# A change to a kernel

A Trainium2 kernel in Tile. Each change is traced through the code before it is run; then its result is given, and at the end why.

## The inputs

From the reference program:

~~~python
D_MODEL = 1024
BATCH = 1
SEQ = 512
DEPTH = 2
A_HEADS = 4
A_HEAD_DIM = 128
D_A = A_HEADS * A_HEAD_DIM
CHUNK = 128
B_GROUPS = 4
D_B = D_MODEL - D_A
B_CONV = 3
D_IN_AB = 2 * D_A + 3 * D_B
D_RNN = D_MODEL
LRU_HEADS = 8
LRU_HEAD_DIM = D_RNN // LRU_HEADS
C_CONV = 4
LRU_C = 8.0
N_GROUPS = 4
EXPERTS_PER_GROUP = 8
N_EXPERTS = N_GROUPS * EXPERTS_PER_GROUP
TOP_K = 2
D_EXPERT = 512
MOE_BLOCK = 128
N_EVEN = (DEPTH + 1) // 2
N_ODD = DEPTH // 2
EPS = 1e-6
kernel_name = "hybrid_gmlp_shortconv_rglru_hmoe"
_drawn_inputs = setup_inputs
def setup_inputs(seed: int = 0) -> dict:
    key = jax.random.key(seed)
    ks = jax.random.split(key, 26)
    def nrm(k, shape, scale):
        return jax.random.normal(k, shape, jnp.float32) * scale
    a8 = jax.random.uniform(ks[17], (N_ODD, D_RNN), jnp.float32, 0.9, 0.999)
    a_base = a8 ** (1.0 / LRU_C)
    c_lambda = jnp.log(a_base) - jnp.log1p(-a_base)
    return {
        "x": nrm(ks[0], (BATCH, SEQ, D_MODEL), 1.0),
        "norm_mix_g": 1.0 + nrm(ks[1], (DEPTH, D_MODEL), 0.05),
        "norm_ffn_g": 1.0 + nrm(ks[2], (DEPTH, D_MODEL), 0.05),
        "norm_final_g": 1.0 + nrm(ks[3], (D_MODEL,), 0.05),
        "ab_w_in": nrm(ks[4], (N_EVEN, D_MODEL, D_IN_AB), D_MODEL ** -0.5),
        "a_ln_g": 1.0 + nrm(ks[5], (N_EVEN, D_A), 0.05),
        "a_ws": nrm(ks[6], (N_EVEN, A_HEADS, CHUNK, CHUNK), CHUNK ** -0.5),
        "a_ws_b": 1.0 + nrm(ks[7], (N_EVEN, A_HEADS, CHUNK), 0.1),
        "b_conv_w": nrm(ks[8], (N_EVEN, B_CONV, D_B), B_CONV ** -0.5),
        "ab_w_out": nrm(ks[9], (N_EVEN, D_A + D_B, D_MODEL), (D_A + D_B) ** -0.5),
        "c_w_in": nrm(ks[10], (N_ODD, D_MODEL, 2 * D_RNN), D_MODEL ** -0.5),
        "c_conv_w": nrm(ks[11], (N_ODD, C_CONV, D_RNN), C_CONV ** -0.5),
        "c_conv_b": nrm(ks[12], (N_ODD, D_RNN), 0.01),
        "c_w_a": nrm(ks[13], (N_ODD, LRU_HEADS, LRU_HEAD_DIM, LRU_HEAD_DIM), LRU_HEAD_DIM ** -0.5),
        "c_b_a": nrm(ks[14], (N_ODD, D_RNN), 0.01),
        "c_w_x": nrm(ks[15], (N_ODD, LRU_HEADS, LRU_HEAD_DIM, LRU_HEAD_DIM), LRU_HEAD_DIM ** -0.5),
        "c_b_x": nrm(ks[16], (N_ODD, D_RNN), 0.01),
        "c_lambda": c_lambda,
        "c_w_out": nrm(ks[18], (N_ODD, D_RNN, D_MODEL), D_RNN ** -0.5),
        "moe_w_rg": nrm(ks[19], (DEPTH, D_MODEL, N_GROUPS), D_MODEL ** -0.5),
        "moe_b_rg": nrm(ks[20], (DEPTH, N_GROUPS), 0.01),
        "moe_w_re": nrm(ks[21], (DEPTH, D_MODEL, N_EXPERTS), D_MODEL ** -0.5),
        "moe_b_re": nrm(ks[22], (DEPTH, N_EXPERTS), 0.01),
        "moe_w_gate": nrm(ks[23], (DEPTH, N_EXPERTS, D_MODEL, D_EXPERT), D_MODEL ** -0.5),
        "moe_w_up": nrm(ks[24], (DEPTH, N_EXPERTS, D_MODEL, D_EXPERT), D_MODEL ** -0.5),
        "moe_w_down": nrm(ks[25], (DEPTH, N_EXPERTS, D_EXPERT, D_MODEL), D_EXPERT ** -0.5),
    }
def setup_inputs(seed=0):
    import zlib
    import numpy as np
    out = dict(_drawn_inputs(seed))
    spreads = {}
    factors = {'c_b_a': 31.624, 'c_b_x': 8.0, 'moe_b_rg': 6.356, 'moe_b_re': 3.293}
    for name, (base, spread) in spreads.items():
        noise = np.random.default_rng([zlib.crc32(name.encode()), seed]).standard_normal(out[name].shape)
        drawn = base * np.exp(spread * noise) if base else spread * noise
        out[name] = __import__('jax').numpy.asarray(drawn.astype(out[name].dtype))
    for name, factor in factors.items():
        out[name] = (out[name] * factor).astype(out[name].dtype)
    return out
~~~

## The kernel

This version passes the check below. Parts that the changes do not touch are left out, as marked.

~~~python
from collections import deque
from contextlib import ExitStack
import concourse.bass as bass
import concourse.tile as tile
from concourse import mybir
from concourse._compat import with_exitstack
F32 = mybir.dt.float32
F32R = mybir.dt.float32r
BF = mybir.dt.bfloat16
I32 = mybir.dt.int32
U32 = mybir.dt.uint32
AF = mybir.ActivationFunctionType
OP = mybir.AluOpType
AX = mybir.AxisListType
ENG = mybir.EngineType
P = 128
T = 512
NT = 4
D = 1024
NJ = 8
NE = 32
CAP = 64
NPAIR = NE // 2
NQ = NPAIR // 2
NOV = 16
NPT = NPAIR + NOV // 2
EPS = 1e-6
RING = 10
AHEAD = 2
FIRST = (0, 4, 1, 5, 2, 3, 6, 7)
WAKE = (18, 7, 9, 5, 3, 16, 4)
BIG = 1.0e6
LOW = -3.0e38
@with_exitstack
def hybrid_trunk(ctx: ExitStack, tc: tile.TileContext, x, norm_mix_g, norm_ffn_g, norm_final_g,
# ... lines 36 to 40 left out
    V, A, G, TE, SY = nc.vector, nc.scalar, nc.gpsimd, nc.tensor, nc.sync
    cons = ctx.enter_context(tc.tile_pool(name="cons", bufs=1))
    ringp = ctx.enter_context(tc.tile_pool(name="ring", bufs=RING))
    big = ctx.enter_context(tc.tile_pool(name="big", bufs=1))
    ps = ctx.enter_context(tc.tile_pool(name="ps", bufs=1, space=bass.MemoryType.PSUM))
    ctx.enter_context(tc.manual_schedule())
    def bank(i, name, shape=(P, 512), dtype=F32):
        return ps.tile(list(shape), dtype, tag=f"b{i}", name=name)
    def f(ap):
        return ap.bitcast(F32)
    stream = []
    def units(kind, u, src, slot="w"):
        n = src.shape[1] * src.shape[2] // 2048
        k = src.shape[1] // n
        for i in range(n):
            stream.append((kind, u, src[:, i * k:(i + 1) * k, :], slot))
    def moe_stream(l):
        slots = ["D1"] + ["w"] * RING + ["Q", "X"] + (["D0", "D1"] + ["w"] * RING) * (NPAIR + 1)
        n = 0
        for i in range(NPAIR):
            parts = [(w, NJ, t) for w in (moe_w_gate, moe_w_up) for t in range(4)]
            if i == 0:
                parts = [parts[k] for k in FIRST]
            for w, k, t in parts + [(moe_w_down, 4, t) for t in range(4)]:
                rows_of_both = w[l, 2 * i:2 * i + 2].rearrange("e (p j) f -> p e j f", j=k)
                stream.append(("moe", i, rows_of_both[:, :, t * k // 4:(t + 1) * k // 4, :], slots[n]))
                n += 1
    Y0 = (4, 5, 6, 7, 0, 1, 2, 3)
    Y1 = tuple(range(NJ))
    def blocks_of(w):
        return w.rearrange("(j p) f -> p j f", p=P)
# ... lines 72 to 78 left out
    for u in (2, 3, 0, 1):
        units("wi1", u, c_w3[:, :, u * 512:(u + 1) * 512])
        if u == 2:
            stream.append(("wax", 0, [w[0].rearrange("h i j -> i h j") for w in (c_w_a, c_w_x)], "C1"))
    for u in range(2):
        units("wo1", u, c_o3[:, :, u * 512:(u + 1) * 512])
    moe_stream(1)
    ring, aside = deque(), deque()
    pos = [0, 0]
    stop_at = [len(stream)]
    free = {"w": RING, "D0": 0, "D1": 1, "Q": 0, "X": 0, "C1": 0}
    def prefetch():
        while pos[0] < stop_at[0] and free[stream[pos[0]][3]]:
            _, _, src, slot = stream[pos[0]]
            pos[0] += 1
            free[slot] -= 1
            pool = ringp if slot == "w" else big
            if isinstance(src, list):
                t = pool.tile([P, len(src), src[0].shape[1], src[0].shape[2]], F32, tag=slot, name="w")
                for i, part in enumerate(src):
                    SY.dma_start(t[:, i], part)
            else:
                t = pool.tile([P, *src.shape[1:]], F32, tag={"X": "C1"}.get(slot, slot), name="w")
                SY.dma_start(t, src)
            if slot == "C1":
                aside.append(t)
            else:
                ring.append((t, slot))
    def take(kind, u):
        while stream[pos[1]][3] == "C1":
            pos[1] += 1
        k, v, _, _ = stream[pos[1]]
        assert (k, v) == (kind, u), (k, v, kind, u)
        pos[1] += 1
        t, slot = ring.popleft()
        used.append(slot)
        return t
    used = deque()
    def done(n=1):
        for _ in range(n):
            free[used.popleft()] += 1
        prefetch()
    bg = deque()
    def later(fn, cost=0.6, must=True):
        bg.append((fn, cost, must))
    def pump(budget):
        while bg and budget > 0:
            fn, cost, _ = bg.popleft()
            fn()
            budget -= cost
    def flush():
        while any(must for _, _, must in bg):
            bg.popleft()[0]()
    def buf(k, shape, name, dtype=F32):
        return big.tile([P, *shape], dtype, tag=f"q{k}", name=name)
    def four(t, name, dtype=F32, tag="Q"):
        four = big.tile([P, 4, t], dtype, tag=tag, name=name)
        return [four[:, k] for k in range(4)]
    def wake(b, n):
        o = bank(b, "wake", (P, P))
        for _ in range(n):
            TE.matmul(o, ident, ident, start=True, stop=True)
    rows0 = big.tile([NJ, P], F32, tag="K", name="rows0")
    SY.dma_start(rows0, norm_mix_g[0].rearrange("(m p) -> m p", p=P))
    xin = [big.tile([P, 2, D], F32, tag=f"C{i}", name="xin") for i in range(2)]
    x_t = x[0].rearrange("(c p) d -> p c d", p=P)
    for c in range(NT):
        SY.dma_start(xin[c // 2][:, c % 2, :], x_t[:, c, :])
    rows = cons.tile([P, P], F32, name="rows")
    V.memset(rows, 0.0)
    vecs = [(0, b_conv_w[0].rearrange("k (m p) -> (k m) p", p=P)),
            (12, a_ln_g[0].rearrange("(m p) -> m p", p=P)),
            (120, a_ws_b[0]),
            (88, norm_mix_g[1].rearrange("(m p) -> m p", p=P)),
            (96, norm_ffn_g.rearrange("l (m p) -> (l m) p", p=P)),
            (16, c_conv_w[0].rearrange("k (m p) -> (k m) p", p=P)),
            (48, c_conv_b[0].rearrange("(m p) -> m p", p=P)),
            (56, c_b_a[0].rearrange("(m p) -> m p", p=P)),
            (64, c_b_x[0].rearrange("(m p) -> m p", p=P)),
            (72, c_lambda[0].rearrange("(m p) -> m p", p=P)),
            (112, norm_final_g.rearrange("(m p) -> m p", p=P))]
    ji = big.tile([P, P], I32, tag="t21", name="ji")
    G.iota(ji, pattern=[[1, P]], base=0, channel_multiplier=-1)
    iota = cons.tile([P, 256], F32, name="iota")
    G.iota(iota, pattern=[[1, 256]], base=0, channel_multiplier=0, allow_small_or_imprecise_dtypes=True)
    pidx = cons.tile([P, NPT], F32, name="pidx")
    G.iota(pidx, pattern=[[P, NPT]], base=0, channel_multiplier=1, allow_small_or_imprecise_dtypes=True)
    prow = cons.tile([P, NPT + 1], F32, name="prow")
    G.iota(prow, pattern=[[P, NPT + 1]], base=0, channel_multiplier=0, allow_small_or_imprecise_dtypes=True)
    ident = cons.tile([P, P], F32, name="ident")
    V.tensor_scalar(ident, ji, 0.0, None, op0=OP.is_equal)
    one = cons.tile([P, 1], F32, name="one")
    V.memset(one, 1.0)
    dummy = cons.tile([P, 1], F32, name="dummy")
    def warm(func):
        A.activation(dummy, one, func)
    warm(AF.Sqrt)
    gcol = cons.tile([P, 2, NJ], F32, name="gcol")
    ws = big.tile([P, NT, P], F32, tag="t20", name="ws")
    wr = cons.tile([P, 2, NJ, 36], F32, name="wr")
    upper = cons.tile([P, P], BF, name="upper")
    ones = cons.tile([P, P], BF, name="ones")
    e64 = cons.tile([P, NE], BF, name="e64")
    lim = cons.tile([P, NE], F32, name="lim")
    rank4 = cons.tile([P, 4], F32, name="rank4")
    cols = cons.tile([P, P], F32, name="cols")
    bw = big.tile([P, NT, P], F32, tag="sm1", name="bw")
    wst = big.tile([P, NT, P], F32, tag="sm2", name="wst")
    lc = cons.tile([P, 2, 8], F32, name="lc")
    half = cons.tile([P, 16], F32, name="half")
    prefetch()
    for r, src in vecs:
        SY.dma_start(rows[r:r + src.shape[0], :], src)
    SY.dma_start(rows[124:126, 0:32], moe_b_re)
    SY.dma_start(rows[124:126, 32:36], moe_b_rg)
    SY.dma_start(ws, a_ws[0].rearrange("h t s -> t h s"))
    for l in range(2):
        SY.dma_start(wr[:, l, :, 0:32], blocks_of(moe_w_re[l]))
        SY.dma_start(wr[:, l, :, 32:36], blocks_of(moe_w_rg[l]))
    SY.dma_start(gcol, norm_ffn_g.rearrange("l (p j) -> p l j", j=NJ))
    def late_constants():
        G.affine_select(ws, ws, pattern=[[0, NT], [-1, P]], compare_op=OP.is_ge, fill=0.0, base=0,
                        channel_multiplier=1)
        V.tensor_scalar(upper, ji, 0.0, None, op0=OP.is_gt)
        V.memset(ones, 1.0)
        V.tensor_scalar(e64, iota[:, 0:NE], float(CAP), ident[:, 0:1], op0=OP.mult, op1=OP.mult)
        V.tensor_scalar(lim, iota[:, 0:NE], float(CAP), float(CAP), op0=OP.mult, op1=OP.add)
        V.tensor_scalar(rank4, iota[:, 0:4], -1.0, 4.0, op0=OP.mult, op1=OP.add)
# ... lines 207 to 222 left out
    def lambda_constants(part):
        if part == 0:
            lam["q"] = big.tile([P, 6, 8], F32, tag="lam", name="q")
        ab, ex, w, w2, acc, lo = (lam["q"][:, k] for k in range(6))
        v = cols[:, 72:80]
        if part == 0:
            V.tensor_scalar(ab, v, -1.0, None, op0=OP.mult)
            V.tensor_tensor(ab, ab, v, op=OP.min)
            A.activation(ex, ab, AF.Exp)
            warm(AF.Silu)
            V.tensor_scalar(half, cols[:, 56:72], 0.5, None, op0=OP.mult)
        elif part == 1:
            V.tensor_scalar(w, ex, 2.0, None, op0=OP.add)
            V.reciprocal(w, w)
# ... lines 237 to 239 left out
            for k in (15, 13, 11):
                V.scalar_tensor_tensor(acc, acc, 1.0 / k, w2, op0=OP.add, op1=OP.mult)
        else:
            for k in (9, 7, 5, 3):
                V.scalar_tensor_tensor(acc, acc, 1.0 / k, w2, op0=OP.add, op1=OP.mult)
            V.scalar_tensor_tensor(acc, acc, 1.0, w, op0=OP.add, op1=OP.mult)
            V.tensor_scalar(lo, v, 0.0, -2.0, op0=OP.min, op1=OP.mult)
            V.scalar_tensor_tensor(lc[:, 0], acc, 4.0, lo, op0=OP.mult, op1=OP.add)
            V.tensor_scalar(lc[:, 1], lc[:, 0], -2.0, None, op0=OP.mult)
    xT = big.tile([P, NJ, T], F32, tag="xres", name="xT")
    def gain_row(r, b0, tag):
        g = big.tile([P, D], F32, tag=tag, name="gain")
        for s in range(2):
            pg = bank(b0 + s, f"pg{s}")
            for i in range(4):
                TE.matmul(pg[:, i * P:(i + 1) * P],
                          ident[:, r + 4 * s + i:r + 4 * s + i + 1].to_broadcast([P, P]), rows,
                          start=True, stop=True)
            A.copy(g[:, s * 512:(s + 1) * 512], pg)
        return g
    def rstd_of(ss, n=NT):
        ms = big.tile([P, 3, n], F32, tag="ms", name="ms", bufs=4)
        V.tensor_scalar(ms[:, 0], ss, 1.0 / D, EPS, op0=OP.mult, op1=OP.add)
        return rsqrt(ms)
    def rsqrt(ms):
        y, t = ms[:, 2], ms[:, 1]
        A.activation(t, ms[:, 0], AF.Sqrt)
        V.reciprocal(y, t)
        V.tensor_tensor(t, y, y, op=OP.mult)
        V.scalar_tensor_tensor(t, t, -0.5, ms[:, 0], op0=OP.mult, op1=OP.mult)
        V.scalar_tensor_tensor(y, t, 1.5, y, op0=OP.add, op1=OP.mult)
        return y
    def square_sums(o, sq, first, last, chunks=range(NT)):
        for c in chunks:
            TE.matmul(o[:, c:c + 1], sq[:, c * P:(c + 1) * P], one, start=first and c == 0,
                      stop=last and c == NT - 1)
    class Normed:
        def __init__(self, rstd, gains, b):
            self.hh = big.tile([P, NJ, T], F32R, tag="A", name="hh")
            self.hl = big.tile([P, NJ, T], F32R, tag="B", name="hl")
            self.gains = gains
            self.row = bank(b, "prow")
            for c in range(NT):
                TE.transpose(self.row[:, c * P:(c + 1) * P], rstd[:, c:c + 1].to_broadcast([P, P]), ident)
            self.h = {}
        def make(self, j):
            if j < NJ:
                h = self.h[j] = buf(j % 2, (T,), "h")
                for o in (h,) if j else (self.hh[:, 0, :], h):
                    V.scalar_tensor_tensor(o, xT[:, j, :], self.gains[:, j:j + 1], self.row, op0=OP.mult, op1=OP.mult)
                if j:
                    A.copy(self.hh[:, j, :], h)
            if j:
                V.tensor_tensor(self.hl[:, j - 1, :], self.h[j - 1], f(self.hh)[:, j - 1, :], op=OP.subtract)
        def begin(self):
            wake(3, WAKE[4])
            self.make(0)
            self.make(1)
            for j in range(2, NJ + 1):
                later(lambda j=j: self.make(j), 2)
    def transposed_input():
        pt = bank(0, "pg0", (P, NJ))
        TE.transpose(pt, rows0, ident[0:NJ, 0:NJ])
        wake(7, WAKE[5])
        gains = cons.tile([P, NJ], F32, name="gains0")
        V.tensor_copy(gains, pt)
        ss = big.tile([P, NT], F32, tag="ss", name="ss")
        for c in range(NT):
            xc = xin[c // 2][:, c % 2, :]
            junk = big.tile([P, D], F32, tag="JK"[c % 2], name="junk")
            A.activation(junk, xc, AF.Square, accum_out=ss[:, c:c + 1])
            if c == NT - 1:
                rstd = rstd_of(ss)
            for s in range(2):
                pt = bank(1 + (2 * c + s) % 4, "pxt", (P, 4, P))
                for i in range(4):
                    TE.transpose(pt[:, i, :], xc[:, (4 * s + i) * P:(4 * s + i + 1) * P], ident)
                (A.copy if c == NT - 1 else V.tensor_copy)(xT[:, 4 * s:4 * s + 4, c * P:(c + 1) * P], pt)
        wake(7, WAKE[6])
        return Normed(rstd, gains, 5)
    par = [0]
    def split(w, lo):
        par[0] += 1
        shape = [P, *w.shape[1:]]
        wh = big.tile(shape, F32R, tag=f"w{par[0] % 2}", name="wh")
        wl = big.tile(shape, F32R, tag=f"w{par[0] % 2 + 2}", name="wl")
        A.copy(wh, w)
        lo.tensor_tensor(wl, w, f(wh), op=OP.subtract)
        return wh, wl
    first = {}
    def ahead(kind, u, lo=V):
        w = take(kind, u)
        first[kind, u] = w, split(w[:, 0, :], lo)
    def unit(kind, u, b0, step, budget=1.9, begin=lambda: None, lo=V, then=lambda: None):
        o = [bank(b0 + m, f"pu{m}") for m in range(4)]
        if (kind, u) not in first:
            ahead(kind, u, lo)
        w, nxt = first.pop((kind, u))
        begin()
        for j in range(NJ):
            wh, wl = nxt
            if j + 1 < NJ:
                if j % 4 == 3:
                    w = take(kind, u)
                nxt = split(w[:, (j + 1) % 4, :], lo)
            else:
                then()
            if j % 4 == 3:
                done()
            step(o, wh, wl, j, j == 0, j == NJ - 1)
            pump(budget)
        flush()
        return o
    def first_out(kind):
        w = take(kind, 0)
        first[kind, 0] = w, split(w[:, :, 0:P], V)
    def columns_of(n, low=1):
        def step(o, wh, wl, j, first, last):
            products = [(wh, n.hh), (wl, n.hh)]
            products.insert(low, (wh, n.hl))
            for i, (a, b) in enumerate(products):
                for m in range(4):
                    TE.matmul(o[m], a[:, m * P:(m + 1) * P], b[:, j, :], start=first and i == 0, stop=last and i == 2)
        return step
    def rows_of(n):
        def step(o, wh, wl, j, first, last):
            for i, (a, b) in enumerate(((n.hh, wh), (n.hl, wh), (n.hh, wl))):
                for c in range(NT):
                    TE.matmul(o[c], a[:, j, c * P:(c + 1) * P], b, start=first and i == 0, stop=last and i == 2)
        return step
    class Y:
        def __init__(self):
            self.parts = {}
        def part(self, tag, n, i):
            if tag not in self.parts:
                self.parts[tag] = big.tile([P, n, T], F32R, tag=tag, name="y")
            return self.parts[tag][:, i, :]
        def hi(self, j):
            return self.part(f"C{j // 4}", 4, j % 4)
        def lo(self, j):
            return self.part("D0", 4, j) if j < 4 else self.part("JK"[j // 2 - 2], 2, j % 2)
        def put(self, j, y, lo=V):
            A.copy(self.hi(j), y)
            lo.tensor_tensor(self.lo(j), y, f(self.hi(j)), op=OP.subtract)
    def mixer0():
        n = transposed_input()
        y = Y()
        step = columns_of(n)
        ahead("wi0", 3, G)
        o = unit("wi0", 3, 0, columns_of(n, 2), 2.0, n.begin, then=lambda: ahead("wi0", 4))
        late_constants()
        gc = [buf(m, (T,), "gc") for m in range(4)]
# ... lines 392 to 396 left out
        later(columns, 0.6)
        later(lambda: warm(AF.Gelu_apprx_tanh), 0.1)
        o = unit("wi0", 4, 4, step, then=lambda: ahead("wi0", 1))
        def conv(m, k):
            if k == 0:
                V.tensor_scalar(gc[m], z[m][:, 0:T], cols[:, m:m + 1], None, op0=OP.mult)
            else:
                V.scalar_tensor_tensor(gc[m], z[m][:, k:k + T], cols[:, 4 * k + m:4 * k + m + 1], gc[m],
                                       op0=OP.mult, op1=OP.add)
        for m in range(4):
            later(lambda m=m, o=o: V.tensor_tensor(z[m][:, 2:], o[m], gc[m], op=OP.mult))
        for m in range(4):
            for k in range(3):
                later(lambda m=m, k=k: conv(m, k))
        o = unit("wi0", 1, 0, rows_of(n), 2.4, then=lambda: ahead("wi0", 2))
        vn = four(T, "vn")
        st = big.tile([P, NT, 6], F32, tag="st", name="st")
        mv = big.tile([P, NT, 2], F32, tag="mv", name="mv")
        ms = big.tile([P, 3, NT], F32, tag="ms0", name="ms")
        def vstat(c, o=o):
            A.activation(vn[c], o[c], AF.Gelu_apprx_tanh)
            V.bn_stats(st[:, c, :], vn[c])
            V.bn_aggr(mv[:, c, :], st[:, c, :])
        def vnorm():
            V.tensor_scalar(ms[:, 0], mv[:, :, 1], 1.0, EPS, op0=OP.mult, op1=OP.add)
            r = rsqrt(ms)
            for c in range(NT):
                V.tensor_scalar(vn[c], vn[c], mv[:, c, 0:1], r[:, c:c + 1], op0=OP.subtract, op1=OP.mult)
            warm(AF.Gelu_apprx_tanh)
        for c in range(NT):
            later(lambda c=c: vstat(c), 0.7)
        later(vnorm, 1.9)
        o = unit("wi0", 2, 4, step, then=lambda: ahead("wi0", 0))
        mixed = []
        mx = {}
        def gate_b(m, o=o):
            V.tensor_tensor(gc[m], o[m], gc[m], op=OP.mult)
        def mix(m):
            mx[m] = bank(4 + m, f"mx{m}")
            for c in range(NT):
                TE.matmul(mx[m][:, c * P:(c + 1) * P], vn[c][:, m * P:(m + 1) * P], wst[:, m, :],
                          start=True, stop=True)
        def bias(m):
            if m == 0:
                mixed.extend(four(T, "mixed"))
            V.scalar_tensor_tensor(mixed[m].rearrange("p (c t) -> p c t", c=NT),
                                   mx[m].rearrange("p (c t) -> p c t", c=NT), cols[:, 12 + m:13 + m],
                                   bw[:, m:m + 1, :].to_broadcast([P, NT, P]), op0=OP.mult, op1=OP.add)
# ... lines 445 to 448 left out
        for m in range(4):
            later(lambda m=m: bias(m))
        for m in range(4):
            later(lambda m=m: y.put(4 + m, gc[m]))
        o = unit("wi0", 0, 0, step, then=lambda: first_out("wo0"))
        def gated(m, o=o):
            if m < 4:
                A.activation(o[m], o[m], AF.Gelu_apprx_tanh)
                V.tensor_tensor(mixed[m], o[m], mixed[m], op=OP.mult)
            if m:
                y.put(m - 1, mixed[m - 1])
        for m in range(5):
            later(lambda m=m: gated(m), 1.2)
        return y
    def mixer1(rstd):
        n = Normed(rstd, cols[:, 88:96], 4)
        y = Y()
        step = columns_of(n)
        tags = ("t20", "t21", "sm1", "sm2")
        wax = []
        def recurrence(h0, o):
            hs = range(h0, h0 + 4)
            if h0:
                d1 = big.tile([P, 4, T], F32, tag="D1", name="xc")
                xc = {h: d1[:, h - h0, :] for h in hs}
            else:
                jk = [big.tile([P, 2, T], F32, tag=t, name="xc") for t in "JK"]
                xc = {h: jk[h // 2][:, h % 2, :] for h in hs}
            tr, ti, tt, ths = {}, {}, {}, []
            def conv(h):
                m = h - h0
                A.activation(xc[h], o[m], AF.Identity, scale=cols[:, 40 + h:41 + h], bias=cols[:, 48 + h:49 + h])
                for k in (2, 1, 0):
                    d = 3 - k
                    V.scalar_tensor_tensor(xc[h][:, d:], o[m][:, :T - d], cols[:, 16 + 8 * k + h:17 + 8 * k + h],
                                           xc[h][:, d:], op0=OP.mult, op1=OP.add)
            def gates(h):
                if not wax:
                    wax.append(aside.popleft())
                for g, th in enumerate((tr, ti)):
                    pg = bank(h0 + (h - h0) // 2 * 2 + g, "pgate")
                    TE.matmul(pg, wax[0][:, g, h, :], xc[h], start=True, stop=True)
                    if (h - h0, g) == (2, 0):
                        ths.extend(four(T, "th"))
                    th[h] = ths[2 * (h - h0) + g - 4] if h - h0 > 1 else buf(2 * (h - h0) + g, (T,), "th")
                    A.activation(th[h], pg, AF.Tanh, scale=0.5, bias=half[:, 8 * g + h:8 * g + h + 1])
            def decay(h):
                tt[h] = big.tile([P, T], F32, tag=tags[h - h0], name="tt")
                A.activation(tt[h], tr[h], AF.Tanh, scale=lc[:, 0, h:h + 1], bias=lc[:, 0, h:h + 1])
                A.activation(tr[h], tr[h], AF.Exp, scale=lc[:, 1, h:h + 1], bias=lc[:, 1, h:h + 1])
                q = tr[h]
                V.tensor_scalar(q, q, 0.5, 0.5, op0=OP.mult, op1=OP.add)
                V.scalar_tensor_tensor(ti[h], ti[h], 1.0, xc[h], op0=OP.add, op1=OP.mult)
                V.scalar_tensor_tensor(xc[h], tt[h], 1.0, q, op0=OP.add, op1=OP.mult)
            def newton(h):
                q = tr[h]
                V.scalar_tensor_tensor(q, xc[h], 2.0, q, op0=OP.subtract, op1=OP.mult)
                V.tensor_tensor(ti[h], ti[h], q, op=OP.mult)
                V.tensor_scalar(q, q, -2.0, -1.0, op0=OP.mult, op1=OP.add)
            def roots():
                for h in hs:
                    A.activation(tt[h], tt[h], AF.Sqrt)
                warm(AF.Gelu_apprx_tanh if h0 else AF.Exp)
            def scan(h):
                V.scalar_tensor_tensor(ti[h], ti[h], -1.0, tt[h], op0=OP.mult, op1=OP.mult)
                V.tensor_tensor_scan(xc[h], tr[h], ti[h], 0.0, op0=OP.mult, op1=OP.add)
            return conv, gates, decay, newton, roots, scan, xc
        def gated(h, o, hs, lo=V):
            if h in hs:
                A.activation(o[h % 4], o[h % 4], AF.Gelu_apprx_tanh)
                V.tensor_tensor(hs[h], o[h % 4], hs[h], op=OP.mult)
            if h - 1 in hs:
                y.put(h - 1, hs[h - 1], lo)
        def queue(*slots):
            for slot in slots:
                for i, t in enumerate(slot):
                    later(lambda t=t: t[0](*t[1:]), 1 if i + 1 == len(slot) else 0)
        o = unit("wi1", 2, 0, columns_of(n, 2), 2.0, n.begin, then=lambda: ahead("wi1", 3, G))
        c, g, d, w, roots, s, hs0 = recurrence(0, o)
        queue([(warm, AF.Exp), (c, 0)], [(c, 1)], [(g, 0), (c, 2)], [(c, 3), (g, 1)], [(d, 0), (w, 0)], [(g, 2), (d, 1), (w, 1)], [(g, 3), (d, 2), (w, 2)], [(d, 3), (w, 3)])
        o = unit("wi1", 3, 4, step, 1, lo=G, then=lambda: ahead("wi1", 0, G))
        roots0, s0 = roots, s
        c, g, d, w, roots, s, hs1 = recurrence(4, o)
        queue([(c, 4)], [(c, 5)], [(c, 6)], [(roots0,),(c, 7), (s0, 0)], [(g, 4), (s0, 1)], [(g, 5), (s0, 2), (s0, 3)], [(g, 6), (d, 4)], [(g, 7), (d, 5)])
        o = unit("wi1", 0, 0, step, 1, lo=G, then=lambda: ahead("wi1", 1, G))
        e = lambda m, lo=V: (gated, m, o, hs0, lo)
        queue([(d, 6)], [(d, 7), (w, 4)], [(roots,), (w, 5)], [e(0,G), (s, 4)], [e(1,G),(w, 6), (s, 5)], [e(2,G),(w, 7), (s, 6)], [e(3,G),(s, 7)], [e(4,G)])
        o = unit("wi1", 1, 4, step, 1, lo=G, then=lambda: first_out("wo1"))
        def freed():
            free["D1"] = 1
            prefetch()
        for m in range(4, 9):
            later(lambda m=m, o=o: gated(m, o, hs1), 1.2)
        later(freed, 0)
        return y
    def project(kind, y, js, b0, moe):
        order = [(0, 0), (1, 0), (0, 1), (1, 1)] + [(m, kh) for m in range(2, NJ) for kh in range(2)]
        ws, o = {}, {}
        def piece(n):
            if n == len(order):
                return None
            m, kh = order[n]
            u = m // 4
            if n == 0:
                w, two = first.pop((kind, 0))
                ws[0] = [w, take(kind, 0)]
                return two
            if u not in ws:
                ws[u] = [take(kind, u) for _ in range(2)]
            w = split(ws[u][kh][:, :, m % 4 * P:(m % 4 + 1) * P], V)
            if (m % 4, kh) == (3, 1):
                done(2)
            return w
        nxt = piece(0)
        for n, (m, kh) in enumerate(order):
            wh, wl = nxt
            nxt = piece(n + 1)
            halves = (slice(0, 256), slice(256, 512)) if moe and m == NJ - 1 else (slice(0, T),)
            for i, h in enumerate(halves):
                if not kh:
                    o[m, i] = bank((b0 + (7 if i else m % 2)) % 8, "po", (P, h.stop - h.start))
                for k, (w, part) in enumerate(((wh, y.hi), (wh, y.lo), (wl, y.hi))):
                    for kk in range(4):
                        TE.matmul(o[m, i], w[:, kk, :], part(js[4 * kh + kk])[:, h], start=kh + k + kk == 0,
                                  stop=(kh, k, kk) == (1, 2, 3))
                if kh:
                    V.tensor_tensor(xT[:, m, h], o[m, i], xT[:, m, h], op=OP.add)
                    if len(halves) > 1 and i == 0:
                        moe.sums()
            if n == 0:
                pump(3.5)
            if n == 1:
                pump(1e9)
                if moe:
                    warm(AF.Sqrt)
                free["Q"] = 1
                prefetch()
            if moe and (m > 1 and not kh or (m, kh) == (1, 1)):
                moe.block(m - 1)
        if moe:
            moe.block(NJ - 1)
    class Moe:
        def __init__(self, l, b0):
            self.l = l
            self.b0 = b0
            s1 = big.tile([P, 512], F32, tag="sm1", name="s1")
            self.s2 = big.tile([P, 512], F32, tag="sm2", name="s2")
            self.rt = [big.tile([P, 512], F32, tag=f"t2{k}", name="rt") for k in range(2)]
# ... lines 597 to 599 left out
            self.eb = big.tile([P, NT, NE], BF, tag="eb", name="eb")
            self.brow = self.sm(36)
            misc = bank(b0 + 2, "misc", (P, 512))
            pb = misc[:, 400:436]
            TE.matmul(pb, ident[:, 124 + l:125 + l].to_broadcast([P, P]), rows[:, 0:36], start=True, stop=True)
            V.tensor_copy(self.brow, pb)
            self.pl = misc[:, 0:144].rearrange("p (c e) -> p c e", c=NT)
            self.ss = misc[:, 144:148]
            self.pr = bank((b0 + 6) % 8, "prank", (P, NT + 1, NE))
            self.sq = None
            self.xh = self.xl = None
            self.st = {}
            self.xt = {}
        def sm(self, *shape):
            n = 1
            for d in shape:
                n *= d
            k = 0 if self.used[0] + n <= 512 else 1
            t = self.rt[k][:, self.used[k]:self.used[k] + n]
            self.used[k] += n
            assert self.used[k] <= 512
            if len(shape) == 1:
                return t
            names = "abcd"[:len(shape)]
            return t.rearrange(f"p ({' '.join(names)}) -> p {' '.join(names)}",
                               **{k: d for k, d in zip(names, shape)})
        def block(self, m):
            sq = buf(m % 2, (T,), "sq")
            for h in (slice(0, 2), slice(2, NT)) if m == NJ - 1 else (slice(0, NT),):
                t = slice(h.start * P, h.stop * P)
                A.activation(sq[:, t], xT[:, m, t], AF.Square)
# ... lines 631 to 635 left out
            if m == 0:
                self.acc = buf(2, (T,), "acc")
                self.sq = sq
                self.xh = big.tile([P, NT, NJ, P], F32R, tag="A", name="xh")
                self.xl = big.tile([P, NT, NJ, P], F32R, tag="B", name="xl")
            elif m < NJ - 1:
                G.tensor_tensor(self.acc, self.sq if m == 1 else self.acc, sq, op=OP.add)
            pt = bank(self.b0 + 3, "ptr")
            for c in range(NT):
                TE.transpose(pt[:, c * P:(c + 1) * P], xT[:, m, c * P:(c + 1) * P], ident)
            def rows_of_block(t):
                return t[:, :, :, 16 * m:16 * m + 16].rearrange("t c j q -> t c q j")
            pt4 = pt.rearrange("t (c q j) -> t c q j", c=NT, j=NJ)
            def parts():
                A.copy(rows_of_block(self.xh), pt4)
                V.tensor_tensor(rows_of_block(self.xl), pt4, rows_of_block(f(self.xh)), op=OP.subtract)
            if m < NJ - 1:
                parts()
            else:
                self.last_parts = parts
        def sums(self):
            square_sums(self.ss, self.acc, False, False)
        def choose(self):
# ... lines 659 to 674 left out
            ix = big.tile([P, NT, 8], U32, tag="ix", name="ix")
# ... lines 676 to 682 left out
            V.tensor_tensor(self.eb, self.e12[:, 0], self.e12[:, 1], op=OP.add)
            wake((self.b0 + 7) % 8, WAKE[0])
            for c in range(NT):
                pr = self.pr[:, c, :]
# ... lines 687 to 703 left out
        def spread(self, q):
            at = self.slot
            if q:
                at = big.tile([P, 2, NT], F32, tag="sq", name="at", bufs=2)
                V.tensor_scalar(at, self.slot, -256.0 * q, None, op0=OP.add)
            self.st[q] = [buf(i, (2, 256), "st", F32R) for i in range(2)]
            tmp = [big.tile([P, 2, 256], F32, tag=f"w{2 + i}", name="tmp") for i in range(2)]
            for c in (2, 3, 0, 1):
                e = G if c > 1 and q == 0 else V
                e.tensor_scalar(tmp[c // 2][:, c % 2], iota[:, 0:256], at[:, 0, c:c + 1], None, op0=OP.is_equal)
                if c < 2:
# ... lines 715 to 719 left out
        def gather(self, q, j, n=256, st=None):
            if j == 0:
                self.xt[q] = big.tile([P, NJ, n], F32, tag=f"C{q % 2}" if q < NQ else "C1", name="xt")
            st = st or (lambda c: self.st[q][c // 2][:, c % 2])
            px = bank((5, 4 if q == 0 else 0)[j % 2] if q < NQ else 5, "px", (P, n))
            for c in range(NT):
                TE.matmul(px, self.xh[:, c, j, :], st(c), start=(c == 0), stop=False)
                TE.matmul(px, self.xl[:, c, j, :], st(c), start=False, stop=(c == NT - 1))
            g = gcol[:, self.l, j:j + 1]
            A.activation(self.xt[q][:, j, :], px, AF.Copy, scale=g)
        def gates(self):
            sm, pr = self.sm, self.pr
            for cc in range(NT):
                TE.matmul(pr[:, NT, :], ones, self.eb[:, cc, :], start=(cc == 0), stop=(cc == NT - 1))
            wake((self.b0 + 7) % 8, WAKE[1])
            cnt, nb, ends, adj, one32 = sm(NE), sm(NE), sm(NE), sm(NE), sm(NE)
            V.tensor_copy(cnt, pr[:, NT, :])
# ... lines 737 to 763 left out
            self.po = big.tile([P, 2 * NT, P], F32, tag="J", name="po")
# ... lines 765 to 767 left out
        def gate_values(self):
# ... lines 769 to 771 left out
            V.tensor_tensor(d21, self.v8[:, :, 1], self.v8[:, :, 0], op=OP.subtract)
            A.activation(ex, ex, AF.Exp)
            A.activation(d21, d21, AF.Exp)
            warm(AF.Silu)
            gsum = sm(NT)
            V.tensor_reduce(gsum, ex, op=OP.add, axis=AX.X)
# ... lines 778 to 786 left out
        def extras(self):
            sm, ends = self.sm, self.ends
            self.obf = big.tile([P, NOV], F32, tag="obf", name="obf")
# ... lines 790 to 800 left out
            self.cnt_i = big.tile([1, 1], I32, tag="cnt_i", name="cnt_i")
            V.tensor_copy(self.cnt_i, nit[0:1, 0:1])
        def by_slot(self):
            pgs = bank(6, "pgs", (P, 2, NPT))
            for i in range(2 * NT):
                TE.matmul(pgs, self.po[:, i], self.gp[:, :, i, :], start=(i == 0), stop=(i == 2 * NT - 1))
            self.gs = big.tile([P, 2, NPT], F32, tag="gs", name="gs")
            V.tensor_copy(self.gs, pgs)
        def slot_rows(self):
            self.sr = big.tile([P, 2, T], F32, tag="K", name="sr")
            for k in range(2):
                pb = bank(6 + k, f"psr{k}")
                for c in range(NT):
                    TE.transpose(pb[:, c * P:(c + 1) * P], self.slots[:, k, c:c + 1].to_broadcast([P, P]), ident)
                A.copy(self.sr[:, k], pb)
        def place(self, col, tag="w0"):
            sp = big.tile([P, T], F32R, tag=tag, name="sp")
            tmp = buf(2, (T,), "tmp")
            V.tensor_scalar(tmp, self.sr[:, 0], col, None, op0=OP.is_equal)
            V.scalar_tensor_tensor(sp, self.sr[:, 1], col, tmp, op0=OP.is_equal, op1=OP.add)
            return sp
        def combine(self, sp, yh, yl, after=None):
            def step(i):
                b = (2, 3, 6, 7)[i % 4]
                pc = bank(b, f"pc{b}")
                if self.l:
                    c, s = divmod(i, 2)
                    d = self.rows[:, c, s * 512:(s + 1) * 512]
                    pairs = [(sp[:, c * P:(c + 1) * P], y[s]) for y in (yh, yl)]
                else:
                    d = xT[:, i, :]
                    pairs = [(y[i // 4][:, i % 4 * P:(i % 4 + 1) * P], sp) for y in (yh, yl)]
                for n, (a, b) in enumerate(pairs):
                    TE.matmul(pc, a, b, start=(n == 0), stop=(n == 1))
                V.tensor_tensor(d, pc, d, op=OP.add)
                if after:
                    after(i, self)
            return [lambda i=i: step(i) for i in range(NJ)]
        def token_rows(self):
            self.rows = big.tile([P, NT, D], F32, tag="xres", name="rows1")
            for c in range(NT):
                G.tensor_tensor(self.rows[:, c, :].rearrange("t (p j) -> t j p", j=NJ), f(self.xh)[:, c],
                                f(self.xl)[:, c], op=OP.add)
        def two(self, o, xt, w, j, first, last, wide):
            for s in range(2):
                TE.matmul(o[64 * s:64 * s + 64, :], xt[:, 64 * s:64 * s + 64], w[s][:, j, wide],
                          start=first, stop=last)
        def experts(self, xt, by, weights, done, between, during=lambda k, j: None, n=2, mixed=False, out="Q"):
            pg, pu = bank(0, "pg"), bank(1, "pu")
            for k, j in [divmod(n * part + i, NJ) for part in (FIRST if mixed else range(2 * NJ // n)) for i in range(n)]:
# ... lines 851 to 856 left out
                if (k, j) == (0, NJ - 1):
                    between(0)
                    sg = big.tile([P, 512], F32, tag="w1", name="sg")
                    A.activation(sg, pg, AF.Silu, scale=by(1))
            hid = big.tile([P, 512], F32, tag="w2", name="hid")
            V.scalar_tensor_tensor(hid, pu, by(1), sg, op0=OP.mult, op1=OP.mult)
# ... lines 863 to 866 left out
            hT = big.tile([P, 4, P], F32, tag="w3", name="hT")
# ... lines 868 to 870 left out
            for k in range(4):
                for s in range(2):
                    if n == 1:
                        w = weights(2, 2 * k + s)
                    elif s == 0:
                        w = weights(2, k)
                    self.two(pd[s], hT[:, k], w, 0, k == 0, k == 3,
                             slice(512 * s, 512 * s + 512) if n > 1 else slice(0, 512))
                done()
            between(3)
            y = four(T, "y", F32R, out)
            yh, yl = y[0:2], y[2:4]
            for s in range(2):
                A.activation(yh[s], pd[s], AF.Copy, scale=by(0))
                V.scalar_tensor_tensor(yl[s], pd[s], by(0), f(yh[s]), op0=OP.mult, op1=OP.subtract)
            return yh, yl
        def blocks(self, after):
            steps = []
            n_over = None
            for p in range(NPAIR):
# ... lines 891 to 894 left out
                rows = [lambda j=j: self.gather(q + 1, j)
                        for j in (range(4 * r, 4 * r + 4) if p > 1 else range(NJ) if p else ())] if q < NQ - 1 else []
                def whole(n):
                    for _ in range(n):
                        if rows:
                            rows.pop(0)()
                        if steps:
                            steps.pop(0)()
                def during(k, j):
                    if (p, k, j) == (0, 1, 3):
                        self.gate_values()
                    if p == 0 and k == 0 and j % 2 == 0:
                        for i in (j, j + 1):
                            self.gather(0, i)
                def between(n):
# ... lines 910 to 917 left out
                    if n == 1:
                        for _ in range(min(2, len(rows))):
                            rows.pop(0)()
                        if steps:
                            steps.pop(0)()
                    if n == 2:
                        while rows or steps:
                            whole(1)
                    if n == 3:
                        sp.append(self.place(pidx[:, p:p + 1], "w0" if p < NPAIR - 1 else "D0"))
                    if p == 0 and n == 1:
                        self.slot_rows()
# ... lines 930 to 933 left out
                def weights(k, part):
                    both = take("moe", p)
                    return [both[:, s] for s in range(2)]
# ... lines 937 to 949 left out
        def overflow(self, n_over):
            slot = big.tile([P, 2, NT], F32, tag="sq", name="slot", bufs=2)
            by = big.tile([P, 2, NOV // 2], F32, tag="go", name="by")
            col = big.tile([P, 1], F32, tag="ocol", name="col")
# ... lines 954 to 956 left out
            nxt = big.tile([P, NOV], F32, tag="nxt", name="nxt")
            eid = big.tile([1, 2], I32, tag="eid", name="eid")
            with tc.For_i(0, n_over, 1):
# ... lines 960 to 964 left out
                for c in range(NT):
                    tmp = big.tile([P, P], F32, tag=f"w{2 + c % 2}", name="tmp")
# ... lines 967 to 971 left out
                def loaded(k, part):
                    src, n = ((moe_w_gate, NJ), (moe_w_up, NJ), (moe_w_down, 4))[k]
                    j, h = (part, 0) if k < 2 else divmod(part, 2)
                    w = []
                    for s in range(2):
                        w.append(big.tile([P, 1, 512], F32, tag=f"sm{s + 1}", name="wo"))
                        e = src[self.l][bass.ds(ids[s], 1)].rearrange("o (p j) f -> p (o j) f", j=n)
                        SY.dma_start(w[s], e[:, j:j + 1, 512 * h:512 * h + 512])
                    return w
# ... lines 981 to 985 left out
                for t, w in ((self.obf, 2), (by[:, 0], 1), (by[:, 1], 1)):
                    n = t.shape[1]
                    V.tensor_copy(nxt[:, 0:n - w], t[:, w:n])
                    V.tensor_copy(t[:, 0:n - w], nxt[:, 0:n - w])
    def moe_after(kind, y, js, l, b0, after, stop_here):
        if stop_here:
            return project(kind, y, js, b0, None)
# ... lines 993 to 1005 left out
    def store():
        o = out[0].rearrange("(c p) d -> p c d", p=P)
        for j in range(NJ):
            pt = bank(j % 8, "pst", (P, NT, P))
            for c in range(NT):
                TE.transpose(pt[:, c, :], xT[:, j, c * P:(c + 1) * P], ident)
            r = buf(j % 4, (NT, P), "r")
            V.tensor_copy(r, pt)
            SY.dma_start(o[:, :, j * P:(j + 1) * P], r)
    class Sums:
        def __init__(self, b):
            self.o = bank(b, "pss", (P, NT))
            self.sq = {}
        def __call__(self, i):
            self.sq[i] = buf(i % 4, (T,), "sq")
            A.activation(self.sq[i], xT[:, i, :], AF.Square)
            for e, a, b in {1: [(G, 1, 0)], 3: [(G, 3, 2), (G, 3, 1)], 7: [(V, 5, 4), (V, 7, 6), (V, 7, 5)]}.get(i, []):
                e.tensor_tensor(self.sq[a], self.sq[a], self.sq[b], op=OP.add)
            if i == 7:
                square_sums(self.o, self.sq[3], True, False)
                wake(1, WAKE[2])
                square_sums(self.o, self.sq[7], False, True)
                wake(1, WAKE[3])
    y = mixer0()
    late = []
    def sums(i, m):
        if not late:
            late.append(Sums(5))
        late[0](i)
# ... lines 1035 to 1043 left out
    def norm_of(k):
        ms = big.tile([P, 3, 1], F32, tag="ms", name="ms", bufs=4)
        x, y, t = ms[:, 0], ms[:, 1], ms[:, 2]
        ss = fin["ss"][:, k]
        def mean():
            V.tensor_tensor(y, ss[:, 0:1], ss[:, 1:2], op=OP.add)
            V.tensor_scalar(x, y, 1.0 / D, EPS, op0=OP.mult, op1=OP.add)
            A.activation(t, x, AF.Sqrt)
        def inverse():
            V.reciprocal(y, t)
            V.tensor_tensor(t, y, y, op=OP.mult)
        def newton():
            V.scalar_tensor_tensor(t, t, -0.5, x, op0=OP.mult, op1=OP.mult)
            V.scalar_tensor_tensor(y, t, 1.5, y, op0=OP.add, op1=OP.mult)
        return [mean, inverse, newton, y]
    def finish(i, m):
        c, s = divmod(i, 2)
        if not fin:
            fin["ss"] = big.tile([P, NT, 2], F32, tag="ss", name="ss")
            fin["r"] = [big.tile([P, D], F32, tag=t, name="r") for t in ("A", "B", "D0", "D1")]
        r = fin["r"]
        def half(k, h):
            return r[k][:, h * 512:h * 512 + 512], m.rows[:, k, h * 512:h * 512 + 512], m.gain[:, h * 512:h * 512 + 512]
# ... lines 1067 to 1072 left out
        step = [(), (), (0, 0), (0, 1), (0, 2), (1, 1), (1, 2), (2, 1)][i]
# ... lines 1074 to 1080 left out
        def scaled(k):
            rstd = fin[k][3]
            a = half(k, 0)[0]
            A.activation(a, a, AF.Copy, scale=rstd)
            a, b, g = half(k, 1)
            V.scalar_tensor_tensor(a, b, rstd, g, op0=OP.mult, op1=OP.mult)
            SY.dma_start(o[:, k, :], r[k])
# ... lines 1088 to 1099 left out
_INS = ['x', 'norm_mix_g', 'norm_ffn_g', 'norm_final_g',
# ... lines 1101 to 1103 left out
_OUTS = [((1, 512, 1024), 'float32')]
def kernel(**inputs):
# ... lines 1106 to 1112 left out
    for name in _INS:
        a = _np.ascontiguousarray(inputs[name])
        arrays[f"in_{name}_dram"] = a
        args.append(nc.dram_tensor(f"in_{name}_dram", a.shape, _mybir.dt.from_np(a.dtype), kind="ExternalInput").ap())
    for i, (shape, dtype) in enumerate(_OUTS):
        dt = _mybir.dt.from_np(_np.dtype(dtype))
        args.append(nc.dram_tensor(f"out_{i}_dram", shape, dt, kind="ExternalOutput").ap())
# ... lines 1120 to 1125 left out
~~~

## The check

Each version is built for the chip and then run in the instruction-level simulator with its race detector on. The run must end, and the outputs must be finite and agree with the reference within bounds. A version can fail by a data race, a semaphore race, a deadlock, NaN or inf, wrong values, a read of memory that it has not written, or a refusal by the build. The simulator fills memory that was never written with NaN and refuses most reads of bytes that still belong to an earlier tile. Tile gives a tile its slot at its first write; tiles of one tag take their slots in the order in which the code first writes them, while other ready work may be reordered; a deadlock over slots is found when the kernel is built. The race detector takes semaphore waits and drains, with what follows from them, as order. Queue order serves between TensorE's matmuls and transposes, except in the row-tile case below; on another engine it does not order a compute instruction's write after an earlier compute instruction's read, whatever the distance. It also counts as data races, when nothing orders them, two engines on one PSUM bank and 32-partition quadrant, reads included; two matmuls from different row tiles of one tiling mode into one bank and quadrant; and two Pool instructions in which different Q7 cores both read or both write the same 16 partitions, the cores being counted from each operand's start partition. A wait on an engine's compute instruction covers its earlier compute instructions. Most reads of SBUF or PSUM bytes last written under another tensor's name are refused, padding included.

## Change 1, to the kernel above

~~~diff
--- before.py
+++ after.py
@@ -169,6 +169,8 @@
     V.tensor_scalar(ident, ji, 0.0, None, op0=OP.is_equal)
     one = cons.tile([P, 1], F32, name="one")
     V.memset(one, 1.0)
+    minus = cons.tile([P, 1], F32, name="minus")
+    V.memset(minus, -1.0)
     dummy = cons.tile([P, 1], F32, name="dummy")
     def warm(func):
         A.activation(dummy, one, func)
@@ -318,32 +320,35 @@
         wake(7, WAKE[6])
         return Normed(rstd, gains, 5)
     par = [0]
-    def split(w, lo):
-        par[0] += 1
-        shape = [P, *w.shape[1:]]
-        wh = big.tile(shape, F32R, tag=f"w{par[0] % 2}", name="wh")
-        wl = big.tile(shape, F32R, tag=f"w{par[0] % 2 + 2}", name="wl")
+    def split(w, lo, into=None):
+        if into:
+            wh, wl = into
+        else:
+            par[0] += 1
+            shape = [P, *w.shape[1:]]
+            wh = big.tile(shape, F32R, tag=f"w{par[0] % 2}", name="wh")
+            wl = big.tile(shape, F32R, tag=f"w{par[0] % 2 + 2}", name="wl")
         A.copy(wh, w)
         lo.tensor_tensor(wl, w, f(wh), op=OP.subtract)
         return wh, wl
-    first = {}
-    def ahead(kind, u, lo=V):
-        w = take(kind, u)
-        first[kind, u] = w, split(w[:, 0, :], lo)
-    def unit(kind, u, b0, step, budget=1.9, begin=lambda: None, lo=V, then=lambda: None):
+    first, halves, rows_ahead = {}, {}, {}
+    def row_of(kind, u, j):
+        if (kind, u, j // 4) not in halves:
+            halves[kind, u, j // 4] = take(kind, u)
+        return halves[kind, u, j // 4][:, j % 4, :]
+    def ahead(kind, u, lo=V, j=0, into=None):
+        rows_ahead[kind, u, j] = split(row_of(kind, u, j), lo, into)
+    def unit(kind, u, b0, step, budget=1.9, begin=lambda: None, lo=lambda j: V, then=lambda: None):
         o = [bank(b0 + m, f"pu{m}") for m in range(4)]
-        if (kind, u) not in first:
-            ahead(kind, u, lo)
-        w, nxt = first.pop((kind, u))
+        if (kind, u, 0) not in rows_ahead:
+            ahead(kind, u, lo(0))
         begin()
         for j in range(NJ):
-            wh, wl = nxt
-            if j + 1 < NJ:
-                if j % 4 == 3:
-                    w = take(kind, u)
-                nxt = split(w[:, (j + 1) % 4, :], lo)
-            else:
+            wh, wl = rows_ahead.pop((kind, u, j))
+            if j + 1 == NJ:
                 then()
+            elif (kind, u, j + 1) not in rows_ahead:
+                ahead(kind, u, lo(j + 1), j + 1)
             if j % 4 == 3:
                 done()
             step(o, wh, wl, j, j == 0, j == NJ - 1)
@@ -504,7 +509,7 @@
                 q = tr[h]
                 V.scalar_tensor_tensor(q, xc[h], 2.0, q, op0=OP.subtract, op1=OP.mult)
                 V.tensor_tensor(ti[h], ti[h], q, op=OP.mult)
-                V.tensor_scalar(q, q, -2.0, -1.0, op0=OP.mult, op1=OP.add)
+                A.activation(q, q, AF.Identity, scale=-2.0, bias=minus)
             def roots():
                 for h in hs:
                     A.activation(tt[h], tt[h], AF.Sqrt)
@@ -523,17 +528,28 @@
             for slot in slots:
                 for i, t in enumerate(slot):
                     later(lambda t=t: t[0](*t[1:]), 1 if i + 1 == len(slot) else 0)
-        o = unit("wi1", 2, 0, columns_of(n, 2), 2.0, n.begin, then=lambda: ahead("wi1", 3, G))
+        def begin():
+            warm(AF.Exp)
+            n.begin()
+        def rows_of_3():
+            hi, lo = (big.tile([P, 4, T], F32R, tag=t, name="ahead") for t in ("C0", "D0"))
+            both = big.tile([P, 4, T], F32R, tag="D1", name="ahead")
+            for j in range(6):
+                ahead("wi1", 3, V, j, (hi[:, j], lo[:, j]) if j < 4 else (both[:, j - 4], both[:, j - 2]))
+        o = unit("wi1", 2, 0, columns_of(n, 2), 2.0, begin, then=rows_of_3)
         c, g, d, w, roots, s, hs0 = recurrence(0, o)
-        queue([(warm, AF.Exp), (c, 0)], [(c, 1)], [(g, 0), (c, 2)], [(c, 3), (g, 1)], [(d, 0), (w, 0)], [(g, 2), (d, 1), (w, 1)], [(g, 3), (d, 2), (w, 2)], [(d, 3), (w, 3)])
-        o = unit("wi1", 3, 4, step, 1, lo=G, then=lambda: ahead("wi1", 0, G))
+        queue([(c, 0)], [(c, 1)], [(g, 0), (c, 2)], [(c, 3), (g, 1)], [(d, 0), (w, 0)], [(g, 2), (d, 1), (w, 1)],
+              [(g, 3), (d, 2), (w, 2)], [(d, 3), (w, 3)])
+        o = unit("wi1", 3, 4, step, 1, then=lambda: ahead("wi1", 0))
         roots0, s0 = roots, s
         c, g, d, w, roots, s, hs1 = recurrence(4, o)
-        queue([(c, 4)], [(c, 5)], [(c, 6)], [(roots0,),(c, 7), (s0, 0)], [(g, 4), (s0, 1)], [(g, 5), (s0, 2), (s0, 3)], [(g, 6), (d, 4)], [(g, 7), (d, 5)])
-        o = unit("wi1", 0, 0, step, 1, lo=G, then=lambda: ahead("wi1", 1, G))
-        e = lambda m, lo=V: (gated, m, o, hs0, lo)
-        queue([(d, 6)], [(d, 7), (w, 4)], [(roots,), (w, 5)], [e(0,G), (s, 4)], [e(1,G),(w, 6), (s, 5)], [e(2,G),(w, 7), (s, 6)], [e(3,G),(s, 7)], [e(4,G)])
-        o = unit("wi1", 1, 4, step, 1, lo=G, then=lambda: first_out("wo1"))
+        queue([(c, 4)], [(c, 5), (roots0,)], [(c, 6)], [(g, 4), (c, 7)], [(g, 5), (s0, 0), (s0, 1)],
+              [(g, 6), (s0, 2), (d, 4)], [(g, 7), (s0, 3), (d, 5)], [(w, 4), (d, 6)])
+        o = unit("wi1", 0, 0, step, 1, lo=lambda j: G if j < 5 else V, then=lambda: ahead("wi1", 1))
+        e = lambda m: (gated, m, o, hs0)
+        queue([(d, 7), (w, 5)], [(roots,), (w, 6)], [(w, 7), e(0)], [e(1), (s, 4)], [e(2), (s, 5)], [e(3), (s, 6)],
+              [e(4), (s, 7)])
+        o = unit("wi1", 1, 4, step, 1, then=lambda: first_out("wo1"))
         def freed():
             free["D1"] = 1
             prefetch()
~~~

### Trace

**Step 1. The hunks in order.**
- `minus`: a new `cons` tile [P,1], set to -1.0 on VectorE.
- `split(..., into)`: may write wh and wl into given slices instead of tags w0 to w3.
- `row_of`, `ahead`, `unit`: take halves into `halves`, keep splits in `rows_ahead`, and `lo` becomes a function of j.
- `newton`: its last affine moves to ScalarE with `bias=minus`.
- `begin` and `rows_of_3`: an early Exp warm-up, then six rows of unit 3 split into tags C0, D0 and D1.
- Queues: roots, gates and scans are reordered. This touches tags q0 to q3, Q, t20, t21, sm1, sm2, J, K, D1 and banks 0 to 7.

**Step 2. Names and `minus`.** `V.memset(minus, -1.0)` precedes every use, under the same name. `A.activation(q, q, AF.Identity, scale=-2.0, bias=minus)` gives -2q-1, as the removed line did. A [P,1] pointer bias is legal for ScalarE. The local `halves` in `project` shadows the new dictionary only there, and `first` is still defined for `first_out`. Closed.

**Step 3. Do the weight halves come in stream order?**
- `units` gives 8*512/2048 = 2 halves of 4 rows for each wi1 unit.
- Unit 2: j=0 uses half 0. At j=3 `ahead(..., 4)` takes half 1, then `done()` frees half 0.
- At j=7, `then()` runs `rows_of_3`. Rows 0 to 3 take 3a, rows 4 and 5 take 3b, and `used` is [2b, 3a, 3b]. `done()` pops 2b.
- Unit 3: j=0 to 4 find the next row in `rows_ahead`. At j=5 and j=6 rows 6 and 7 are split. `done()` at j=3 pops 3a, whose four rows are already split; at j=7 it pops 3b.

Were both halves fetched? RING is 10, and after the `done()` at j=3 the ring can hold 3a and 3b. The earlier version took 3a at the same place, beyond the C1 entry, and 3b is the next "w" entry. The order holds.

**Step 4. Indices and tags of the rows ahead.** For j=4 and 5 the slices are `both[:, 0]` with `both[:, 2]`, and `both[:, 1]` with `both[:, 3]`: distinct, each 512 wide. C0, D0 and D1 tiles are [P,4,T], 8 KiB per partition like the others of those tags. The next C0 and D0 users are `y.hi(0)` and `y.lo(0)` in unit 1, after unit 3's reads. The next D1 user is `xc` of `recurrence(4)`, first written by conv(4) after unit 3. A D1 weight of the next MoE waits for `freed`; the earlier reset lies in left-out lines, and mixer1 has no reset before the unchanged D1 `xc` tile. Nothing fails here on the printed lines.

**Step 5. Queue of unit 3, and its banks.** The eight slots have cost 1 each and `pump(1)` runs one per j. gates(0) uses banks 0 and 1 after conv(0) and conv(1); gates(2) uses banks 2 and 3 after conv(2) and conv(3). Only the warm-up left this queue; it now runs in `begin`. Closed.

**Step 6. Queue of unit 0: banks.** The slots are c4; c5, roots0; c6; g4, c7; g5, s0(0), s0(1); g6, s0(2), d4; g7, s0(3), d5; w4, d6. gates(4) needs banks 4 and 5, and conv(4) and conv(5) have read them. gates(6) needs banks 6 and 7, after conv(6) and conv(7). The banks close.

**Step 7. Queue of unit 0: do the `th` tiles have free slots?** `th[h] = ... buf(2 * (h - h0) + g, (T,), "th")` for h-h0 of 0 or 1.
- h=0: tr[0] is tag q0, ti[0] is tag q1.
- h=4: tr[4] is tag q0, ti[4] is tag q1.

`big` has bufs=1, and `buf` gives no other count, so q0 has one slot. When is tr[0] last read? In `scan(0)`: `V.tensor_tensor_scan(xc[h], tr[h], ti[h], ...)`, which also reads ti[0]. Before the change, s0(0) came in the slot before g4. Now g4 is in slot 4 and s0(0) in slot 5. The write of tr[4] by `A.activation(th[h], pg, AF.Tanh, ...)` must therefore wait for a read issued later.

**Step 8. Can the later scan still get ahead?** Could VectorE reach s0(0) while ScalarE waits? The queues:
- ScalarE: tanh of g4 (needs the q0 slot), then the Identity activation of conv(7).
- VectorE: the three `scalar_tensor_tensor` of conv(7), then s0(0).

conv(7)'s vector work reads `xc[7]`, written by that Identity activation. So g4 waits for s0(0), s0(0) stands behind conv(7) on VectorE, and conv(7) waits for an activation behind g4. `tc.manual_schedule()` is entered at the top, so the written order applies. The Trainium skill's PSUM page says ScalarE and VectorE queues are strict FIFO, so neither engine can pass its blocked head. The cycle closes.

**Step 9. The rest of that queue.** g5 writes q2 and q3 before s0(1) reads tr[1] and ti[1] there. g6 calls `four(T, "th")` on tag Q before s0(2) and s0(3) read the earlier Q tile. The former order, s0(0), g4, s0(1), g5, s0(2), s0(3), g6, matched these releases exactly; the new one breaks every pair.

**Step 10. Queue of unit 1.** roots follows d7, w4 to w7 precede their scans, and gated(m) follows the scans of hs0. gated(4) only puts row 3. No arithmetic dependency is inverted. The move of `y.put`'s subtract to VectorE changes no operand.

**Step 11. Weighing.** The arithmetic, rows ahead and banks hold. The slot cycle on q0 is independent of data and timing, and is met before any output. No wrong data is expected first, since Tile holds the new tile until the old one's readers finish. The remaining doubt is whether the builder would move s0(0) ahead despite the manual schedule. The forecast is a deadlock over tile slots, found at the build.

Verdict before the run: it deadlocks (chance of passing: 5 in 100).

### Result

The version deadlocked.

~~~text
DeadlockException: Deadlock detected!
Tile w_5764 (needed by I-5765, InstDMACopy from kernel.py::102) is waiting for a slot of tag 'D1' of pool 'big' (bufs=1); all of that tag's slots are held by xc_5311.
Tile th_5399 (needed by I-5400, InstActivation from kernel.py::499) is waiting for a slot of tag 'q0' of pool 'big' (bufs=1); all of that tag's slots are held by th_5168.
Tile pgate_5425 (needed by I-5426, InstMatmult from kernel.py::495) is waiting for a slot of tag 'b4' of pool 'ps' (bufs=1); all of that tag's slots are held by pgate_5397.
If the tiles on a line above must be live at the same time, raise bufs= for their tag or give some of them another tag.
  line 1136, in kernel: with _tile.TileContext(nc) as tc:
~~~

## Trying a fix

Steps 7 to 9 found it: `th_5399` is gates(4)'s tanh tile, `th_5168` the q0 tile that `s0(0)` still has to read; `pgate_5425` and `w_5764` wait downstream. Each scan must precede the gates that reuse its slot, both Q scans before `(g, 6)`.

~~~diff
--- before.py
+++ after.py
@@ -544,6 +544,6 @@
         roots0, s0 = roots, s
         c, g, d, w, roots, s, hs1 = recurrence(4, o)
-        queue([(c, 4)], [(c, 5), (roots0,)], [(c, 6)], [(g, 4), (c, 7)], [(g, 5), (s0, 0), (s0, 1)],
-              [(g, 6), (s0, 2), (d, 4)], [(g, 7), (s0, 3), (d, 5)], [(w, 4), (d, 6)])
+        queue([(c, 4)], [(c, 5), (roots0,)], [(c, 6), (s0, 0)], [(g, 4), (c, 7), (s0, 1)],
+              [(g, 5), (s0, 2), (s0, 3)], [(g, 6), (d, 4)], [(g, 7), (d, 5)], [(w, 4), (d, 6)])
         o = unit("wi1", 0, 0, step, 1, lo=lambda j: G if j < 5 else V, then=lambda: ahead("wi1", 1))
         e = lambda m: (gated, m, o, hs0)
~~~

q0 and q1 are released by `s0(0)` before `(g, 4)`, q2 and q3 by `s0(1)` before `(g, 5)`, Q by `s0(2)` and `s0(3)` before `(g, 6)`. Eight slots remain, `roots0` precedes every scan, and the decays still follow the scans whose `tt` tags they reuse. Banks 4 to 7 are read by the convolutions first. A second fault in the early rows on C0, D0 and D1, which rests partly on left-out lines, is the remaining risk. Chance of passing: 86 in 100.

The patched version passed the check.

The run confirms the reordered queue and shows no second fault behind it; the patched version was not run on a chip. It cures the fault and gives up only the new places of `s0` in unit 0's queue; no run tested the early rows alone. "Each scan must precede the gates" is too strong: the cycle also needs the scan to stand on VectorE behind work that waits for a ScalarE instruction queued after the blocked tanh, such as `conv(7)` in step 8. The forecast's remaining risk rested partly on left-out lines.

## Why change 1 failed

The deciding rule is the one slot of `q0`, from `bufs=1`, together with in-order ScalarE and VectorE queues, from the PSUM page of the Trainium skill, under `tc.manual_schedule()`. Before the change the queue protected these lines: each scan of the first half was issued ahead of the gates whose tanh tiles took its slots, so no activation waited for a scan queued behind work that needed a ScalarE instruction issued after that activation.

On a chip. The build stops while the instructions are being ordered, so no program exists and nothing reaches a chip.

The trace in hindsight. The forecast of a deadlock was right. Step 7 decided it by finding the shared tag with the scan issued later, and step 8 closed the cycle through `conv(7)`. Step 8's list for VectorE leaves out one entry: `lo(5)` is `V`, so the subtract of row 5's split also stands ahead of `s0(0)`, and it reads a copy that ScalarE makes behind the tanh of `gates(4)`. That is a second way to the same cycle. Step 4 is wrong that all other tiles of its tags take 8 KiB: `sp` under `D0` and `r` under `D0` and `D1` are smaller, which does not bear on the deadlock. Step 6 tested banks for `gates(4)` and `gates(6)` and did not list `gates(5)`, which returns to banks 4 and 5; the message shows that wait, but it follows from the `q0` one.

The result settles the doubt of step 11: the builder did not move `scan(0)` ahead. Step 9's further inversions, on `q2`, `q3` and tag `Q`, are absent from the patched version, where `(s0, 1)` precedes `(g, 5)` and both last scans precede `(g, 6)`. Step 4 left the earlier `D1` reset to left-out lines; the patched version passed with the early rows in place.

To carry over. When a queue of deferred work is reordered under a manual schedule, check for each tag whose slots are all held that the last use of the tile giving up its slot is issued before the first writer of the new one, or at least does not wait, by its operands or by its place in a queue, for that writer or for work queued behind it.
